# A change to a kernel

A Trainium2 kernel in raw Bass. Each change is traced through the code before it is run; then its result is given, and at the end why.

## The inputs

From the reference program:

~~~python
D_MODEL = 1024
BATCH = 1
SEQ = 128
DEPTH = 2
DEC_BATCH = 1
DEC_SEQ = 512
PAST_LEN = 128
GRID_W = 64
N_MIXERS = 2
N_MLA_LAYERS = (DEPTH + 1) // 2
N_NAT_LAYERS = DEPTH // 2
MLA_HEADS = 16
MLA_NOPE_DIM = 64
MLA_ROPE_DIM = 32
MLA_V_DIM = 64
MLA_Q_LORA = 384
MLA_KV_LORA = 256
MLA_IN_DIM = MLA_Q_LORA + MLA_KV_LORA + MLA_ROPE_DIM
MLA_SCALE = (MLA_NOPE_DIM + MLA_ROPE_DIM) ** -0.5
ROPE_THETA = 10000.0
NAT_HEADS = 16
NAT_HEAD_DIM = D_MODEL // NAT_HEADS
NAT_SCALE = NAT_HEAD_DIM ** -0.5
WIN_H = 8
WIN_W = 16
Q_COLS = WIN_W
K_COLS = 2 * WIN_W
N_COL_BLOCKS = GRID_W // Q_COLS
N_EXPERTS = 16
N_GROUPS = 4
EXPERTS_PER_GROUP = N_EXPERTS // N_GROUPS
TOPK_GROUPS = 1
TOP_K = 2
D_EXPERT = 256
Q_BLOCK = 128
NORM_EPS = 1e-6
NEG_INF = -1e30
kernel_name = 'hybrid_mla_natten_grouped_moe_diffusion_step'
~~~

The reference program's inputs, by name, type and shape:

~~~text
x_prompt: float32 [1, 128, 1024]
x_sample: float32 [1, 512, 1024]
cache_mla_ckv: float32 [1, 1, 128, 256]
cache_mla_krope: float32 [1, 1, 128, 32]
cache_nat_k: float32 [1, 1, 128, 16, 64]
cache_nat_v: float32 [1, 1, 128, 16, 64]
c: float32 [1, 1024]
c_ctx: float32 [1024]
w_ada: float32 [2, 1024, 6144]
b_ada: float32 [2, 6144]
norm_mix: float32 [2, 1024]
norm_ffn: float32 [2, 1024]
norm_final: float32 [1024]
mla_w_in: float32 [1, 1024, 672]
mla_q_norm: float32 [1, 384]
mla_w_uq: float32 [1, 384, 1536]
mla_kv_norm: float32 [1, 256]
mla_w_ukv: float32 [1, 256, 2048]
mla_w_o: float32 [1, 1024, 1024]
nat_w_qkv: float32 [1, 1024, 3072]
nat_rpb: float32 [1, 16, 15, 31]
nat_w_o: float32 [1, 1024, 1024]
w_router: float32 [1024, 16]
router_bias: float32 [16]
moe_w_gate: float32 [2, 16, 1024, 256]
moe_w_up: float32 [2, 16, 1024, 256]
moe_w_down: float32 [2, 16, 256, 1024]
~~~

## The kernel

This version passes the check below. Parts that the changes do not touch are left out, as marked.

~~~python
from contextlib import ExitStack
import numpy as np
import concourse.bass as bass
from concourse import mybir
F32 = mybir.dt.float32
I32 = mybir.dt.int32
U32 = mybir.dt.uint32
ALU = mybir.AluOpType
ACT = mybir.ActivationFunctionType
AXX = mybir.AxisListType.X
P = 128
D = 1024
# ... lines 13 to 16 left out
DEPTH = 2
# ... lines 18 to 25 left out
E, G4, DE = 16, 4, 256
# ... lines 27 to 34 left out
XTILES = 9
MAXT = E + XTILES
TILES = MAXT + 2
STAT = E - 1
# ... lines 39 to 68 left out
        at = C_MASK + n * LOCAL
# ... lines 70 to 98 left out
def build(nc, a, o):
    with ExitStack() as ctx:
# ... lines 101 to 105 left out
        X = sb("resid", NT * D)
# ... lines 107 to 117 left out
        rt = sb("route", 1340 + 96)
        rti = sb("slot_of", 6 * NT, P, U32)
        rtx = sb("tiles", 40, 1, I32)
        wrt = sb("wrouter", KD * E)
        info = sb("info", 30)
        rbias = rt[:, 1420:1436]
# ... lines 124 to 141 left out
        def bank(b, n=512, at=0):
            return PS[:, b * 512 + at:b * 512 + at + n]
# ... lines 144 to 157 left out
        PTm = [R[:, 0:1408], rt[:, 0:1408]]
        ckc = R[:, 5376:5632]
        acc = [R[:, 4864 + c * 512:4864 + (c + 1) * 512] for c in range(2)]
        ropet = rt[:, 0:1024].rearrange("p (n h x i) -> p n h x i", n=4, h=H, x=2)
# ... lines 162 to 177 left out
        yb = [big(13568 + i * D, D) for i in range(2)]
        grow = big(512, D)
# ... lines 180 to 184 left out
        tok_at, gate_at = info[:, 0:STAT], info[:, STAT:2 * STAT]
        place = big(9344, 2 * NT * P).rearrange("p (q n) -> p q n", n=P)
        in_tile = big(10624, 2 * NT * TILES).rearrange("p (q n) -> p q n", n=TILES)
        paid = big(10896, 4 * NT * TILES).rearrange("p (q x n) -> p q x n", x=2, n=TILES)
# ... lines 189 to 202 left out
        upto_M = [rt[:, MZ:MZ + E]] + [big(6400 + t * E, E) for t in range(NT - 1)]
# ... lines 204 to 225 left out
        def upto(norm, tiles):
            return NORMS.index(norm) * NT + tiles
        def hcol(norm, tiles):
            return upto(norm, tiles) + (3 if norm != "m0" else 0)
        def turned(norm, halves):
            return {"m0": 0, "f0": NT, "m1": 3 * NT, "f1": 4 * NT}[norm] + halves
        def plain(norm, tiles):
            return ("m0", "m1", "fin").index(norm) * NT + tiles
        def hrow(norm, tiles):
            return STORED.index(norm) * NT + tiles
# ... lines 236 to 266 left out
        rr_lt, rr_lc, rr_lg, rr_sg, rr_m, rr_cnt, rr_tot, rr_tab, rr_hot, rr_info = (sem(n) for n in (
# ... lines 268 to 272 left out
        e_gw, e_dw, e_gi, e_ys = ([[sem(f"moe{l}_{n}{i}") for i in range(2)] for l in range(DEPTH)] for n in (
# ... lines 274 to 278 left out
        (e_tr, e_ta, e_td, e_gu, e_sg, e_ga, e_ac, e_at, e_ae, e_dn, e_gr, e_yd) = (
            [sem(f"moe{l}_{n}") for l in range(DEPTH)] for n in (
                "rowsT", "rowsT_act", "rowsT_dve", "gateup", "sigmoid", "silu", "acts", "actsT", "actsT_sbuf",
                "down", "gate_rows", "y_rows"))
# ... lines 283 to 352 left out
        def _(sp):
            sp.dma_start(vecs[0:16, :], a["cond"]).then_inc(s_vec, 16)
            sp.dma_start(const[:, :], a["const"][:, 0:NCONST]).then_inc(s_const, 16)
            def static_load(g, n):
# ... lines 357 to 360 left out
                if slot == 3:
                    half = src.shape[1] // 2
                    sp.dma_start(R[:, 0:half], src[:, 0:half]).then_inc(w_in[slot], 16)
                    sp.dma_start(R[:, half:2 * half], src[:, half:]).then_inc(w_half, 16)
# ... lines 365 to 383 left out
            for l in range(DEPTH):
# ... lines 385 to 387 left out
                def load_dn(n):
                    b = n % 4
                    sp.dma_start(DN[b], a["down"][l][EXPERT[n]]).then_inc(d_in[b], 16)
# ... lines 391 to 421 left out
                for n in range(5, STAT):
                    sp.wait_ge(e_gu[l], n - 4)
                    load_gu(n)
                    sp.wait_ge(e_dn[l], n - 4)
                    load_dn(n - 1)
                sp.wait_ge(rr_tab, l + 1)
                trips = sp.value_load(rtx[0:1, 31:32], min_val=1, max_val=5)
                with sp.Fori(0, trips) as i:
                    free = sp.value_load(rtx[0:1, bass.ds(i + MAXT, 1)], min_val=11, max_val=21)
                    for j in range(2):
                        dn = sp.value_load(rtx[0:1, bass.ds(i * 2 + (STAT - 1 + j), 1)], min_val=0, max_val=E - 1)
                        gu = sp.value_load(rtx[0:1, bass.ds(i * 2 + (STAT + j), 1)], min_val=0, max_val=E - 1)
                        sp.wait_ge(e_dn[l], free + j)
                        sp.dma_start(DN[2 + j], a["down"][l][bass.ds(dn, 1)]).then_inc(e_dw[l][j], 16)
                        sp.wait_ge(e_gu[l], free + (j + 1))
# ... lines 437 to 442 left out
                sp.wait_ge(e_dn[l], trips * 2 + (STAT - 2))
                last = sp.value_load(rtx[0:1, bass.ds(trips * 2 + (STAT - 1), 1)], min_val=0, max_val=E - 1)
                sp.dma_start(DN[2], a["down"][l][bass.ds(last, 1)]).then_inc(e_dw[l][0], 16)
# ... lines 446 to 458 left out
        def _(pool):
            chain = [0]
            def link(ins):
                chain[0] += 1
                ins.then_inc(s_pool, 1)
                pool.wait_ge(s_pool, chain[0])
# ... lines 465 to 503 left out
            for l in range(DEPTH):
                for r in range(2):
                    rows = slice(TOK + r * P, TOK + (r + 1) * P)
# ... lines 507 to 513 left out
            def rotate(src, dst, t, nh):
# ... lines 515 to 523 left out
                return pool.tensor_tensor(dst[:, :, :, 1, :], tm[2], tm[3], ALU.add)
# ... lines 525 to 547 left out
            def attention_1():
# ... lines 549 to 554 left out
                def bias_masks(h):
                    pool.wait_ge(b_in[h % 4], 48 * (h // 4 + 1) + 16)
                    for n, v in enumerate((0, 2)):
                        mask = const[:, C_MASK + n * LOCAL:C_MASK + (n + 1) * LOCAL]
                        b = biasb[h % 4][:, v, P:]
                        pool.tensor_tensor(b, b, mask, ALU.add).then_inc(b_ok, 1)
# ... lines 561 to 566 left out
                for j in range(2):
                    pool.wait_ge(g_ea, AT_EA["vproj"] + 9)
                    pool.wait_ge(g_ed, AT_ED["vproj"] + 1)
                    cols = slice(j * 512, (j + 1) * 512)
# ... lines 571 to 576 left out
            pay = rt[:, 1290:1310]
            for l in range(DEPTH):
# ... lines 579 to 594 left out
                pool.wait_ge(rr_info, 2 * l + 1)
                rows_of(first_tok, 1)
                pool.wait_ge(rr_info, 2 * l + 2)
                rows_of(tok_at[:, 2:3], 0)
                def add_rows(token, par):
                    pool.indirect_dma_start(xD[l], bass.IndirectOffsetOnAxis(ap=token.bitcast(U32), axis=0),
                                            yb[par], None, compute_op=ALU.add).then_inc(e_ys[l][par], 16)
                def last_token(n):
                    return last_tok[:, n:n + 1]
                def add_static(n):
                    pool.wait_ge(e_yd[l], n + 1)
# ... lines 606 to 618 left out
                trips = pool.value_load(rtx[0:1, 31:32], min_val=1, max_val=5)
                with pool.Fori(0, trips) as i:
# ... lines 621 to 624 left out
                    for par in range(2):
                        pool.wait_ge(e_gi[l][par], i * 16 + 16 * (8 + par))
                        pool.wait_ge(e_ys[l][par], i * 16 + 16 * 7)
# ... lines 628 to 637 left out
                    for j in range(2):
                        pool.wait_ge(e_yd[l], i * 2 + (STAT + j))
                        pool.wait_ge(e_ys[l][1 - j], landed + (0, 16)[j])
# ... lines 641 to 643 left out
        def _(pe):
            def transpose(dst, src, n=P):
                return pe.transpose(dst, src, const[0:n, C_ID:C_ID + n])
            def transpose_halves(dst, src, at):
                for r in range(2):
                    rows = slice(64 * r, 64 * r + 64)
# ... lines 650 to 717 left out
            M = [rt[:, MZ + t * E:MZ + (t + 1) * E] for t in range(NT)]
            def counts(l, t):
# ... lines 720 to 724 left out
                pe.matmul(bank(7, E, t * E), tri, M[t], start=(t == 0), stop=True).then_inc(rr_cnt, 1)
            def router_columns(l):
                pe.wait_ge(r_g, 96 * l + 32)
                pe.transpose(bank(6, 32, 6 * E), f_rows, const[0:32, C_ID:C_ID + 32]).then_inc(rr_cnt, 1)
            def shift_logits(l):
                pe.wait_ge(rr_tot, 2 * l + 1)
                pe.matmul(bank(6, 2 * E, 6 * E), ones, latG[:, 416:416 + 2 * E], start=True, stop=True).then_inc(rr_cnt, 1)
            def totals(l):
                pe.wait_ge(rr_tot, 2 * l + 2)
                pe.matmul(bank(2, E, E), ones, upto_M[NT - 1], start=True, stop=True).then_inc(rr_cnt, 1)
            def sums_below(l):
                pe.matmul(bank(7, E, (NT - 1) * E), ones, upto_M[NT - 2], start=True, stop=False)
            def tile_tables(l):
                pe.wait_ge(rr_hot, 7 * l + 7)
                for n in range(2 * NT):
                    ins = pe.matmul(bank(6, 2 * TILES), place[:, n, :], paid[:, n], start=(n == 0), stop=(n == 2 * NT - 1))
                ins.then_inc(rr_cnt, 1)
            def first_rows(l, tiles, halves=(0, 1)):
                for t in tiles:
# ... lines 744 to 753 left out
            def first_tokens(l):
# ... lines 755 to 757 left out
                ins.then_inc(rr_cnt, 1)
# ... lines 759 to 962 left out
                            ins = pe.matmul(bank(4 + j), OT[:, k, t * P:(t + 1) * P], w[j][:, k, :], start=(k == 0), stop=(k == KD - 1))
                        ins.then_inc(g_mm, 1)
                        if u == 0:
                            shift_logits(l)
                        if j == 0 and t:
                            if l == 0:
                                mod_transpose(11 + t)
                            logit_parts(l, t - 1)
                    if l == 0 and t < 4:
                        ada(1, t)
                row_transposes(l, NT - 1, 0)
                counts(l, NT - 2)
                first_rows(l, (0,), (0,))
                row_transposes(l, NT - 1, 1)
                first_rows(l, (0,), (1,))
                logit_parts(l, NT - 1)
                first_rows(l, (1,))
                logits(l, NT - 1)
                first_rows(l, (2, NT - 2))
                sums_below(l)
                counts(l, NT - 1)
                totals(l)
                first_rows(l, (NT - 1,)).then_inc(e_tr[l], 1)
                first_tokens(l)
            def moe(l):
                trips = None
                def rows_T(par, gi):
                    pe.wait_ge(e_gi[l][par], gi)
                    for c in range(KD):
                        ins = transpose(bank(3, P, c * P), gat[par][:, c * P:(c + 1) * P])
                    ins.then_inc(e_tr[l], 1)
# ... lines 994 to 1004 stand in the diff
                    pe.wait_ge(e_ac[l], ready)
# ... lines 1006 to 1012 stand in the diff
                        pe.wait_ge(e_yd[l], free)
                    w = DN[b].rearrange("p (k n) -> p k n", k=2)
# ... lines 1015 to 1021 stand in the diff
                        tile_tables(l)
                    rows_T((n + 1) % 2, 16 * (n // 2 + 1))
                    if n:
                        b = (n - 1) % 4
                        down(b, d_in[b], 16 * (DNS[b] * l + (n - 1) // 4 + 1), n, n - 1 or None)
                    acts_T(n + 1)
                pe.wait_ge(rr_tab, l + 1)
                trips = pe.value_load(rtx[0:1, 31:32], min_val=1, max_val=5)
                with pe.Fori(0, trips) as i:
                    gateup(0, e_gw[l][0], i * 16 + 16, i * 2 + (STAT + 1))
                    rows_T(0, i * 16 + 16 * 8)
                    down(2, e_dw[l][0], i * 16 + 16, i * 2 + STAT, i * 2 + (STAT - 1))
                    acts_T(i * 2 + (STAT + 1))
                    gateup(1, e_gw[l][1], i * 16 + 16, i * 2 + (STAT + 2),
                           lambda: down(3, e_dw[l][1], i * 16 + 16, i * 2 + (STAT + 1), i * 2 + STAT))
                    rows_T(1, i * 16 + 16 * 9)
# ... lines 1038 to 1057 stand in the diff
            out_projection(0)
            moe(0)
            def v_unit(u):
                t, j = WIN[u]
                gemm_unit("vproj", u, 512, KD, lambda k: hT[:, k, t * P:(t + 1) * P], lambda k: wv[j][:, k, :])
            x_transposes("m1", 0)
            x_transposes("m1", 1)
            wv = [w_(w_wait(pe, "qkv", 0, 4), KD, 512)]
            for u, (t, j) in enumerate(WIN):
                if u == 2:
                    wv.append(w_(w_wait(pe, "qkv", 0, 5), KD, 512))
                pe.wait_ge(n_ta, hcol("m1", t + 1))
                pe.wait_ge(n_td, hcol("m1", t + 1))
                if u == 0:
                    pe.wait_ge(c_sum, 3)
                v_unit(u)
# ... lines 1074 to 1080 stand in the diff
            for c in range(KD):
                ins = transpose(bank(0, P, c * P), kcr[:, c * P:(c + 1) * P])
            ins.then_inc(kc_tr, 1)
            for n, u in enumerate(QK):
                if n % 4 == 0:
                    w = w_(w_wait(pe, "qkv", 0, u // 4), KD, 512)
                if n == 1:
                    pe.wait_ge(kc_ta, 1)
                if n >= 2:
                    pe.wait_ge(qk_ea, n - 1)
                b = (2, 0)[n % 2]
                m = u % 4
                for n0, n1, bb in ((0, 512, b), (512, 640, b + 1)):
                    for k in range(KD):
                        ins = pe.matmul(bank(bb, n1 - n0), w[:, k, m * P:(m + 1) * P], hT[:, k, n0:n1], start=(k == 0), stop=(k == KD - 1))
                ins.then_inc(qk_mm, 1)
                if n in ADA_QK:
                    ada_summed(7 + ADA_QK.index(n))
                if n == 8:
                    pe.wait_ge(qk_ea, 8)
                    for c in range(KD):
                        ins = transpose(bank(4, P, c * P), kT[:, c, 512:640])
                    ins.then_inc(kc_tr, 1)
            def nat_scores(w):
                p, i = divmod(w, NT)
                t = ORDER[i]
                if w >= 2:
                    pe.wait_ge(a_mx, 2 * NW + 2 * w - 2)
                    if (w - 2) % NT == 0:
                        pe.wait_ge(a_ex, 2 * NW + 2 * w - 2)
                at = 2 * (w % 2)
                half = [slice(64 * par, 64 * par + 64) for par in range(2)]
                if t < CTX:
                    for par in range(2):
                        pe.matmul(bank(at + par, LOCAL), qT[half[par], p, t * P:(t + 1) * P], kT[half[par], p, KEY0[t]:KEY0[t] + LOCAL],
                                  start=True, stop=True)
                for par in range(2):
                    lhs = qT[half[par], p, t * P:(t + 1) * P]
                    if t < CTX:
                        ins = pe.matmul(bank(at + par, P, LOCAL), lhs, kcT[half[par], p, :], start=True, stop=True)
                    else:
                        ins = pe.matmul(bank(at + par, P), lhs, kT[half[par], p, 512:640], start=True, stop=True)
# ... lines 1123 to 1134 left out
                        ins = transpose_halves(PS, Pn[w % 3][par][:, c * P:(c + 1) * P], at + c * 64)
                    ins.then_inc(a_pt, 1)
            def nat_pv(w):
                p, i = divmod(w, NT)
                t = ORDER[i]
                pe.wait_ge(a_pa, NW + w + 1)
                pe.wait_ge(a_pd, NW + w + 1)
                if w >= 2:
                    pe.wait_ge(a_o, NW + w - 1)
                vals = [[nv[:, 0], nv[:, 1], nvc], [nvs[:, 0], nvs[:, 1], nvc], [nvs[:, 1], nvs[:, 2], nvc],
                        [nv[:, 2], nv[:, 3], nvc], [nv[:, 4]]][t]
                for c, v in enumerate(vals):
                    for par in range(2):
                        h = 2 * p + par
                        at = (par * (len(vals) + 1) + c) * P
                        ins = pe.matmul(pv_at(1, w)[64 * par:64 * par + 64],
                                        v[:, h * VD:(h + 1) * VD], PTn[w % 2][:, at:at + P],
                                        start=(c == 0), stop=(c == len(vals) - 1))
                ins.then_inc(a_pv, 1)
            pe.wait_ge(qk_ea, 16)
            pe.wait_ge(kc_ta, 2)
            pe.wait_ge(g_ea, AT_EA["vproj"] + 9)
            pe.wait_ge(g_ed, AT_ED["vproj"] + 1)
            for w in range(NW + 3):
                if w < NW:
                    nat_scores(w)
                if w == 3:
                    pe.wait_ge(vs_in, 192)
                if 2 <= w < NW + 2:
                    nat_pT(w - 2)
                if w >= 3:
# ... lines 1166 to 1172 stand in the diff
            def link(ins):
                chain[0] += 1
                ins.then_inc(s_act, 1)
                act.wait_ge(s_act, chain[0])
            def rms(s, t):
                i = NORMS.index(s)
                ss, sd = (st[:, n + 5 * i:n + 5 * i + 5] for n in (0, 25))
                link(act.activation((HM if s == "m1" else HB)[t], x_(t), ACT.Square, accum_out=ss[:, t:t + 1]))
                act.activation(sd[:, t:t + 1], ss[:, t:t + 1], ACT.Sqrt, scale=1.0 / D, bias=const[:, C_EPS:C_EPS + 1]).then_inc(n_sd, 1)
            def warm(func):
                act.activation(st[:, 140:141], const[:, C_EPS:C_EPS + 1], func)
            def f_stage(l):
                s = f"f{l}"
                def store(t):
                    act.wait_ge(n_hd, 2 * hrow(s, t + 1))
                    act.dma_start(hD[l][t * P:(t + 1) * P, :], HB[t]).then_inc(n_st, 16)
                def columns(t):
                    act.wait_ge(n_tr, turned(s, 2 * t + 1))
                    act.activation(hT[:, 0:4, t * P:(t + 1) * P], bank(0).rearrange("p (c n) -> p c n", c=4), ACT.Copy).then_inc(n_ta, 1)
                def scores(t):
                    act.wait_ge(rr_ls, NT * l + t + 1)
                    sc = rt[:, t * E:(t + 1) * E]
                    act.activation(sc, sc, ACT.Sigmoid).then_inc(rr_sg, 1)
                def parts(t):
                    act.wait_ge(rr_lt, NT * l + t + 1)
                    act.activation(lgT[t % 2], bank(3, P, t % 2 * P), ACT.Copy).then_inc(rr_lc, 1)
                warm(ACT.Sqrt)
                for t in range(NT):
                    if t:
                        columns(t - 1)
                        store(t - 1)
# ... lines 1204 to 1343 left out
            def moe(l):
                def rows_T(ready, b=3):
                    act.wait_ge(e_tr[l], ready)
                    act.activation(gatT[:, 0:4, :], bank(b).rearrange("p (c n) -> p c n", c=4), ACT.Copy).then_inc(e_ta[l], 1)
                def sigmoid(ready, free):
                    act.wait_ge(e_gu[l], ready)
                    if free is not None:
                        act.wait_ge(e_ga[l], free)
# ... lines 1352 to 1357 left out
                trips = act.value_load(rtx[0:1, 31:32], min_val=1, max_val=5)
                with act.Fori(0, trips) as i:
# ... lines 1360 to 1363 left out
                for par in range(2):
                    act.wait_ge(e_ys[l][par], trips * 16 + 16 * 7)
# ... lines 1366 to 1369 left out
                for par in range(2):
                    act.wait_ge(e_gi[l][par], trips * 16 + 16 * 8)
# ... lines 1372 to 1422 left out
        def _(dve):
            chain = [0]
            def link(ins):
                chain[0] += 1
                ins.then_inc(s_dve, 1)
                dve.wait_ge(s_dve, chain[0])
            def tt(dst, x, y, op):
                return dve.tensor_tensor(dst, x, y, op)
# ... lines 1431 to 1454 left out
            def mod_columns(i):
# ... lines 1456 to 1462 left out
                ins = tt(dst, src, vecT[:, at + 4 * j:at + 4 * j + 4].unsqueeze(1).to_broadcast([P, 2, 4]), ALU.add)
                if j >= 2:
                    link(ins)
                    gain = vecT[:, at + 16 + k0:at + 20 + k0].unsqueeze(1).to_broadcast([P, 2, 4])
                    ins = dve.scalar_tensor_tensor(out=dst, in0=dst, scalar=1.0, in1=gain, op0=ALU.add, op1=ALU.mult)
                ins.then_inc(m_md, 1)
            def ada_sums(i):
                w = w_(w_wait(dve, "ada", 1, i - 12), KD, 512)
                dve.wait_ge(m_mm, i)
                for k in range(KD):
                    for c in range(2):
# ... lines 1474 to 1477 left out
                        else:
                            dve.wait_ge(m_acc, n - 1)
                            dve.scalar_tensor_tensor(out=acc[c], in0=w[:, k, :], scalar=by, in1=acc[c], op0=ALU.mult, op1=ALU.add).then_inc(m_acc, 1)
            def ada_rows(i):
# ... lines 1482 to 1487 left out
                ins = tt(modrow[:, :], PS[:, ada_out_at(i):ada_out_at(i) + P], adab[:, 0:P], ALU.add)
                if i % 12 in (8, 9):
                    link(ins)
                    ins = dve.scalar_tensor_tensor(out=modrow[:, :], in0=modrow[:, :], scalar=1.0, in1=adab[:, P:2 * P], op0=ALU.add, op1=ALU.mult)
# ... lines 1492 to 1498 left out
            tt(condT[:, :].rearrange("p (k c) -> p c k", c=2), vecT[:, 0:16].rearrange("p (c k) -> p c k", c=2),
# ... lines 1500 to 1507 left out
            def modulated(ks):
                for c0, c1 in ((0, 256), (256, 512), (512, 640)):
                    for k in ks:
                        c = c0 // 512
                        h = hT[:, k, c0:c1]
                        ins = dve.tensor_scalar(h, h, mod[:, 1, c, k:k + 1], mod[:, 0, c, k:k + 1], ALU.mult, ALU.add)
# ... lines 1514 to 1611 left out
            def pT_out(l, w, dst, src):
                g = NW * l + w
                dve.wait_ge(a_pt, 2 * g + 2)
                if w >= 2:
                    dve.wait_ge(a_o, g - 1)
                dve.tensor_copy(dst, src).then_inc(a_pd, 1)
            def o_out(l, w):
                p, i = divmod(w, NT)
                t = ORDER[i]
                dve.wait_ge(a_pv, NW * l + w + 1)
                tt(OT[:, p, t * P:(t + 1) * P], pv_at(l, w), rinv_row(l, w), ALU.mult).then_inc(a_o, 1)
            for w in range(NW + 2):
                p, i = divmod(w, NT)
                if w < NW:
                    if i == 2 and p + 1 < H // 2:
                        k_half(p + 1)
                    n = 640 if i else P
                    for par in range(2):
                        if par and i == (1 if p else 0):
                            ada_rows(4 + p)
                        dve.wait_ge(a_s, 2 * w + par + 1)
                        if w >= 2:
                            dve.wait_ge(a_ex, 2 * w + par - 3)
                        at = 100 + 2 * (w % 2) + par
                        dve.tensor_reduce(st[:, at:at + 1], bank(2 * par, n), AXX, ALU.max, negate=True).then_inc(a_mx, 1)
                if 1 <= w <= NW:
                    pT_out(0, w - 1, *mla_blocks(w - 1, 1))
                if w >= 2:
                    o_out(0, w - 2)
                if w < NW:
                    rinv(0, w)
# ... lines 1643 to 1656 stand in the diff
                        dve.tensor_scalar(at[:, r::2].bitcast(U32), toks[:, STAT - 1 + r::2], spare, 2048.0, ALU.min, ALU.add)
                dve.tensor_copy(last[:, 1], gates[:, STAT - 1:]).then_inc(e_tab[l], 1)
            def f_stage(l):
                s = f"f{l}"
                i = NORMS.index(s)
                rs = st[:, 50 + 5 * i:55 + 5 * i]
                def v3(at, n=80, t=NT):
                    return rt[:, at:at + n].rearrange("p (t e) -> p t e", t=t)
                sc, bi, tm, pos = (v3(c) for c in (0, 80, 560, 640))
                oh = [v3(320), v3(400)]
                M = v3(MZ)
                two = rs_[:, 0:16].rearrange("p (g j) -> p g j", j=4)
                behind = rt[:, 160:240].rearrange("p (t g j) -> p t g j", t=NT, j=4)
                gm = rt[:, 240:260].rearrange("p (t g) -> p t g", t=NT)
                even = rt[:, 720:784].rearrange("p (g i j) -> p g i j", g=G4, i=4)
                ahead = rt[:, 784:912].rearrange("p (g i j) -> p g i j", g=G4, i=4)
                g_a, key = rs_[:, 16:20], rs_[:, 20:24]
                mx, km = rs_[:, 48:49], rs_[:, 49:50]
# ... lines 1675 to 1681 stand in the diff
                total = bank(2, E, E)
                def reduce(dst, src, op):
                    return dve.tensor_reduce(dst, src, AXX, op)
                def x_half(t, j):
                    u = 2 * t + j
                    dve.wait_ge(g_mm, AT_MM[f"wo{l}"] + u + 1)
                    tt(tmpw[j], bank(4 + j), row(4 + t // CTX)[:, j * 512:(j + 1) * 512], ALU.mult).then_inc(g_ed, 1)
                    dve.wait_ge(g_ed, AT_ED[f"wo{l}"] + u + 1)
                    xs = x_(t)[:, j * 512:(j + 1) * 512]
                    tt(xs, xs, tmpw[j], ALU.add).then_inc(x_rdy, 1)
                def h_scaled(t, j):
                    if j == 0:
                        rstd(s, t)
                        if t == 0:
                            dve.wait_ge(r_ab, 80 * (l + 1))
                        dve.wait_ge(n_rs, upto(s, t + 1))
                    n = slice(j * 512, (j + 1) * 512)
                    return dve.scalar_tensor_tensor(out=HB[t][:, n], in0=x_(t)[:, n], scalar=rs[:, t:t + 1], in1=row(t // CTX)[:, n],
                                                    op0=ALU.mult, op1=ALU.mult)
                def h_shifted(t, j):
                    n = slice(j * 512, (j + 1) * 512)
                    tt(HB[t][:, n], HB[t][:, n], row(2 + t // CTX)[:, n], ALU.add).then_inc(n_hd, 1)
                def h_rows(t):
                    for j in range(2):
                        link(h_scaled(t, j))
                        h_shifted(t, j)
                def columns(t):
                    dve.wait_ge(n_tr, turned(s, 2 * t + 2))
                    dve.tensor_copy(hT[:, 4:8, t * P:(t + 1) * P], bank(1).rearrange("p (c n) -> p c n", c=4)).then_inc(n_td, 1)
                def parts(t):
                    dve.wait_ge(rr_lt, NT * l + t + 1)
                    dve.tensor_copy(lgT[t % 2], bank(3, P, t % 2 * P)).then_inc(rr_lc, 1)
                def logits_out(t):
                    dve.wait_ge(rr_lg, NT * l + t + 1)
                    dve.scalar_tensor_tensor(out=sc[:, t, :], in0=bank(6, E, t * E), scalar=rs[:, t:t + 1], in1=lbias[:, t // CTX],
                                             op0=ALU.mult, op1=ALU.add).then_inc(rr_ls, 1)
                def choose(t):
# ... lines 1719 to 1721 left out
                    link(tt(bi[:, t, :], sc[:, t, :], rbias, ALU.add))
# ... lines 1723 to 1725 left out
                    link(tt(even, other, mine, ALU.is_equal))
                    tt(ahead[:, :, :, 0:4], other, mine, ALU.is_gt)
                    link(tt(ahead[:, :, :, 4:8], even, rk[:, K_TIE:K_TIE + 16].rearrange("p (i j) -> p i j", j=4).unsqueeze(1).to_broadcast([P, G4, 4, 4]),
                            ALU.mult))
                    place_in = behind[:, t]
                    link(reduce(place_in, ahead, ALU.add))
                    link(dve.scalar_tensor_tensor(out=two, in0=place_in, scalar=2.0, in1=b, op0=ALU.is_lt, op1=ALU.mult))
                    link(reduce(g_a, two, ALU.add))
                    link(reduce(mx, g_a, ALU.max))
                    link(dve.scalar_tensor_tensor(out=key, in0=g_a, scalar=mx, in1=first, op0=ALU.is_equal, op1=ALU.mult))
                    link(reduce(km, key, ALU.max))
# ... lines 1737 to 1741 left out
                    elif t == NT - 1:
                        ins.then_inc(rr_m, 1)
                        dve.wait_ge(rr_m, (NT + 1) * (l + 1))
                        tt(upto_M[t], upto_M[t - 1], M[:, t, :], ALU.add).then_inc(rr_tot, 1)
                    else:
                        link(ins)
                        tt(upto_M[t], upto_M[t - 1], M[:, t, :], ALU.add).then_inc(rr_m, 1)
                def first_places(t):
                    dve.wait_ge(rr_cnt, 10 * l + max(t + 3, 4))
                    link(dve.scalar_tensor_tensor(out=u2[:, t], in0=rank[:, t, 0:EXPERT[1] + 1:EXPERT[1]], scalar=1.0, in1=M[:, t, 0:EXPERT[1] + 1:EXPERT[1]], op0=ALU.add, op1=ALU.mult))
                    dve.tensor_scalar(hot[0][:, t, :], rk[:, K_IOTA:K_IOTA + P], u2[:, t, 0:1], None, ALU.is_equal).then_inc(rr_hot, 1)
                dve.memset(bank(3, 2 * P), 0.0).then_inc(rr_m, 1)
                dve.wait_ge(rr_cnt, 10 * l + 1)
# ... lines 1755 to 1757 left out
                for c in range(2):
                    tt(wrf[:, c], router, f_col[:, c, 1].unsqueeze(2).to_broadcast([P, KD, E]), ALU.mult)
                    link(tt(latG[:, 0:P].rearrange("p (k e) -> p k e", e=E), router, f_col[:, c, 0].unsqueeze(2).to_broadcast([P, KD, E]), ALU.mult))
                    link(reduce(wsum[:, c], latG[:, 0:P].rearrange("p (k e) -> p e k", e=E), ALU.add))
                dve.nop().then_inc(rr_tot, 1)
                dve.wait_ge(r_g, 96 * l + 64)
                for t in range(NT):
# ... lines 1765 to 1770 left out
                    if t == 0:
                        dve.wait_ge(rr_cnt, 10 * l + 2)
# ... lines 1773 to 1801 left out
                link(dve.scalar_tensor_tensor(out=rt[:, 320:400].rearrange("p (n j) -> p n j", j=4), in0=rt[:, 160:240].rearrange("p (n j) -> p n j", j=4),
                                              scalar=1.0, in1=every, op0=ALU.is_lt, op1=ALU.mult))
                link(tt(oh[1], M, oh[0], ALU.subtract))
                dve.wait_ge(rr_cnt, 10 * l + 8)
                w3 = wide[:, 0:E * 4].rearrange("p (e j) -> p e j", j=4)
                link(tt(w3, total.unsqueeze(2).to_broadcast([P, E, 4]), rk[:, K_STEP:K_STEP + 4].unsqueeze(1).to_broadcast([P, E, 4]), ALU.is_gt))
                link(reduce(ext, w3, ALU.add))
                w4 = wide.rearrange("p (e f) -> p e f", f=E)
                link(tt(w4, rk[:, K_LT:K_LT + E * E].rearrange("p (e f) -> p e f", f=E), ext.unsqueeze(1).to_broadcast([P, E, E]), ALU.mult))
                link(reduce(base, w4, ALU.add))
                incl = rt[:, 1032:1048]
                tt(incl, base, ext, ALU.add)
                dve.wait_ge(e_tr[l], 1)
                dve.tensor_copy(gatT[:, 4:8, :], bank(5).rearrange("p (c n) -> p c n", c=4)).then_inc(e_td[l], 1)
                dve.wait_ge(n_st, stored(s))
                info_out(l)
                for c in range(2):
                    link(tt(tm, oh[c], sc, ALU.mult))
                    link(reduce(sm[4 + c], tm, ALU.add))
                link(tt(sm[6], sm[4], sm[5], ALU.add))
                link(dve.reciprocal(sm[7], sm[6]))
                for c in range(2):
                    tt(sm[10 + c], sm[4 + c], sm[7], ALU.mult)
                link(dve.scalar_tensor_tensor(out=base, in0=base, scalar=float(P), in1=rk[:, K_BASE:K_BASE + E], op0=ALU.mult, op1=ALU.add))
                link(dve.scalar_tensor_tensor(out=pos, in0=rank, scalar=float(P), in1=base.unsqueeze(1).to_broadcast([P, NT, E]),
                                              op0=ALU.is_ge, op1=ALU.mult))
                link(tt(pos, pos, rank, ALU.add))
                link(tt(pos, pos, const[:, C_T128:C_T128 + E].unsqueeze(1).to_broadcast([P, NT, E]), ALU.add))
                for c in range(2):
                    link(tt(tm, oh[c], pos, ALU.mult))
                    link(reduce(sm[8 + c], tm, ALU.add))
                n = 2 * NT
                link(dve.tensor_copy(rti[:, 0:n], rt[:, 960:970]))
                dve.tensor_scalar(rti[:, n:2 * n], rti[:, 0:n], 7, None, ALU.logical_shift_right)
                link(dve.tensor_scalar(rti[:, 2 * n:], rti[:, 0:n], P - 1, None, ALU.bitwise_and))
                link(dve.tensor_scalar(at, rti[:, n:], 1.0, None, ALU.add))
                link(tt(in_tile, rk[:, K_IOTA:K_IOTA + TILES].unsqueeze(1).to_broadcast([P, n, TILES]),
                        at[:, 0:n].unsqueeze(2).to_broadcast([P, n, TILES]), ALU.is_equal))
                for c in range(2):
                    q = slice(c * NT, (c + 1) * NT)
                    tt(paid[:, q, 0], in_tile[:, q], pay2.unsqueeze(2).to_broadcast([P, NT, TILES]), ALU.mult)
# ... lines 1843 to 1848 stand in the diff
                link(dve.tensor_copy(tx[:, 32:37], const[0:1, C_LANDED:C_LANDED + 5]))
# ... lines 1850 to 1868 stand in the diff
                    dve.scalar_tensor_tensor(out=actv, in0=sig, scalar=gate, in1=bank(0, DE, DE),
                                             op0=ALU.mult, op1=ALU.mult).then_inc(e_ac[l], 1)
                def acts_T(ready):
                    dve.wait_ge(e_at[l], ready)
                    dve.tensor_copy(actT, bank(5, DE).rearrange("p (c n) -> p c n", c=2)).then_inc(e_ae[l], 1)
                def gate_rows(token, first, second):
                    tok = token.bitcast(U32)
                    dve.tensor_scalar(rs_[:, 120:121], tok, float(CTX * P), None, ALU.is_lt)
                    dve.tensor_scalar(rs_[:, 121:122], tok, float(CTX * P), None, ALU.is_ge).then_inc(e_gr[l], 1)
                    dve.wait_ge(e_gr[l], first)
                    dve.tensor_scalar(grow, row(4), rs_[:, 120:121], None, ALU.mult).then_inc(e_gr[l], 1)
                    dve.wait_ge(e_gr[l], second)
                    dve.scalar_tensor_tensor(out=grow, in0=row(5), scalar=rs_[:, 121:122], in1=grow, op0=ALU.mult, op1=ALU.add).then_inc(e_gr[l], 1)
                def y_out(ready, gates, par, free):
                    dve.wait_ge(e_dn[l], ready)
                    dve.wait_ge(e_gr[l], gates)
                    if free is not None:
                        dve.wait_ge(e_ys[l][par], free)
# ... lines 1887 to 1901 stand in the diff
                trips = dve.value_load(rtx[0:1, 31:32], min_val=1, max_val=5)
# ... lines 1903 to 1914 stand in the diff
                    dve.wait_ge(e_gr[l], i * 8 + (base + 6))
                    dve.tensor_copy(moved, last[:, :, 2:13]).then_inc(e_gr[l], 1)
                    dve.wait_ge(e_gr[l], i * 8 + (base + 7))
                    dve.tensor_copy(last[:, :, 0:11], moved).then_inc(e_gr[l], 1)
                dve.wait_ge(e_gr[l], trips * 8 + base)
                gate_rows(last[:, 0, 0:1], trips * 8 + (base + 1), trips * 8 + (base + 2))
                link(dve.tensor_scalar(rs_[:, 122:123], last[:, 0, 0:1].bitcast(U32), 1.0, None, ALU.add))
# ... lines 1922 to 1928 stand in the diff
                tt(x_(t), x_(t), part_at(l, t), ALU.add).then_inc(c_sum, 1)
            f_stage(0)
            moe(0)
            ada_rows(16)
            x_sum(0, 0)
            def v_out(u):
                dve.wait_ge(g_mm, AT_MM["vproj"] + u + 1)
                t, j = WIN[u]
                dve.tensor_copy(nv[:, t, j * 512:(j + 1) * 512], bank(5)).then_inc(g_ed, 1)
            for t in range(NT + 1):
                if t < NT - 1:
                    x_sum(0, t + 1)
                if t < NT:
                    rstd("m1", t)
                    dve.wait_ge(n_rs, upto("m1", t + 1))
                    at = 50 + 5 * NORMS.index("m1") + t
                    dve.tensor_scalar(HM[t], x_(t), st[:, at:at + 1], None, ALU.mult).then_inc(n_ha, 1)
                if t == NT:
                    v_out(1)
                if t >= 1:
                    v = t - 1
                    dve.wait_ge(n_tr, turned("m1", v + 1))
                    for k in range(4, 8):
                        ins = dve.tensor_scalar(hT[:, k, v * P:(v + 1) * P], bank(2 * (v % 2) + 1, P, (k - 4) * P),
                                                mod[:, 1, v // CTX, k:k + 1], mod[:, 0, v // CTX, k:k + 1], ALU.mult, ALU.add)
                    ins.then_inc(n_td, 1)
            for i in range(17, 24):
                ada_sums(i)
                ada_rows(i)
            for w in range(NW + 3):
                if w < NW:
                    p, i = divmod(w, NT)
                    t = ORDER[i]
                    for par in range(2):
# ... lines 1963 to 1968 left out
                        if t < CTX:
# ... lines 1970 to 1975 left out
                            dve.tensor_tensor_reduce(out=Pn[w % 3][par].rearrange("p (k a) -> p k a", a=ROWS),
                                                     in0=bank(2 * (w % 2) + par, 384).rearrange("p (k a) -> p k a", a=ROWS), in1=bias,
                                                     scale=1.0, scalar=-3 * NEG, op0=ALU.add, op1=ALU.min, accum_out=neg).then_inc(a_mx, 1)
                        else:
                            dve.tensor_reduce(neg, bank(2 * (w % 2) + par, P), AXX, ALU.min).then_inc(a_mx, 1)
# ... lines 1981 to 1989 left out
def kernel(**inputs):
# ... lines 1991 to 2000 left out
    down = a["moe_w_down"].reshape(DEPTH, E, 2, P, D).transpose(0, 1, 3, 2, 4)
# ... lines 2002 to 2005 left out
    arrays = {
# ... lines 2007 to 2018 left out
        "down": down.reshape(DEPTH, E, P, 2 * D),
# ... lines 2020 to 2032 left out
    ins = {n[3:]: nc.dram_tensor(n, v.shape, F32, kind="ExternalInput").ap() for n, v in arrays.items()}
# ... lines 2034 to 2041 left out
~~~

## The check

Each version is built for the chip and then run in the instruction-level simulator with its race detector on. The run must end, and the outputs must be finite and agree with the reference within bounds. A version can fail by a data race, a semaphore race, a deadlock, NaN or inf, wrong values, a read of memory that it has not written, or a refusal by the build. The simulator fills memory that was never written with NaN and refuses most reads of bytes that still belong to an earlier tile.

## Change 1, to the kernel above

~~~diff
--- before.py
+++ after.py
@@ -994,11 +994,12 @@
                 def gateup(b, w_in_, w_ready, rows_ready, between=None):
                     pe.wait_ge(w_in_, w_ready)
                     pe.wait_ge(e_ta[l], rows_ready)
-                    pe.wait_ge(e_td[l], rows_ready)
                     w = GU[b].rearrange("p (k n) -> p k n", k=KD)
                     for k in range(KD):
                         if k == 2 and between is not None:
                             between()
+                        if k == 4:
+                            pe.wait_ge(e_td[l], rows_ready)
                         ins = pe.matmul(bank(0), gatT[:, k, :], w[:, k, :], start=(k == 0), stop=(k == KD - 1))
                     ins.then_inc(e_gu[l], 1)
                 def acts_T(ready):
@@ -1006,7 +1007,7 @@
                     for c in range(2):
                         ins = transpose(bank(5, P, c * P), actv[:, c * P:(c + 1) * P])
                     ins.then_inc(e_at[l], 1)
-                def down(b, w_in_, w_ready, tiles, free):
+                def down(b, w_in_, w_ready, tiles, free, by_halves=False):
                     pe.wait_ge(w_in_, w_ready)
                     pe.wait_ge(e_ae[l], tiles)
                     if free is not None:
@@ -1015,7 +1016,8 @@
                     for n in range(2):
                         for k in range(2):
                             ins = pe.matmul(bank(1 + n), actT[:, k, :], w[:, k, n * 512:(n + 1) * 512], start=(k == 0), stop=(k == 1))
-                    ins.then_inc(e_dn[l], 1)
+                        if n or by_halves:
+                            ins.then_inc(e_dn[l], 1)
                 for n in range(STAT):
                     gateup(n % 5, u_in[n % 5], 16 * (3 * l + n // 5 + 1), n + 1)
                     if n == 0:
@@ -1038,20 +1040,21 @@
                     acts_T(i * 2 + (STAT + 2))
                 if l == 0:
                     ada(1, 4)
-                down(2, e_dw[l][0], trips * 16 + 16, trips * 2 + STAT, trips * 2 + (STAT - 1))
-                pe.wait_ge(e_dn[l], trips * 2 + STAT)
+                down(2, e_dw[l][0], trips * 16 + 16, trips * 2 + STAT, trips * 2 + (STAT - 1), True)
                 pe.wait_ge(e_ta[l], trips * 2 + (STAT + 1))
                 pe.wait_ge(e_td[l], trips * 2 + (STAT + 1))
                 pe.wait_ge(e_yd[l], trips * 2 + STAT)
                 pe.wait_ge(e_sel, l + 1)
                 for t in range(4):
-                    last_part(l, t)
-            def last_part(l, t):
+                    last_part(l, t, lambda: pe.wait_ge(e_yd[l], trips * 2 + (STAT + 1)))
+            def last_part(l, t, second_half):
                 if l == 0 and t == 3:
                     pe.wait_ge(m_cp, 17)
                 if t == 4:
                     pe.wait_ge(c_sum, (4, NT + 1)[l])
                 for n in range(2):
+                    if n and t == 0:
+                        second_half()
                     ins = pe.matmul(part_at(l, t)[:, n * 512:(n + 1) * 512], at_token[:, t * P:(t + 1) * P], yb[0][:, n * 512:(n + 1) * 512],
                                     start=True, stop=True)
                 ins.then_inc(c_part, 1)
@@ -1074,7 +1077,7 @@
                 if u < 3:
                     x_transposes("m1", u + 2)
                 if u == 0:
-                    last_part(0, 4)
+                    last_part(0, 4, None)
                 if u in (5, 8):
                     ada_summed(5 + (5, 8).index(u))
             pe.wait_ge(kc_in, 32)
@@ -1166,7 +1169,7 @@
                     nat_pv(w - 3)
             out_projection(1)
             moe(1)
-            last_part(1, 4)
+            last_part(1, 4, None)
         @block.scalar
         def _(act):
             chain = [0]
@@ -1643,14 +1646,15 @@
             def info_out(l):
                 dve.wait_ge(rr_cnt, 10 * l + 9)
                 dve.tensor_scalar(first_tok.bitcast(U32), bank(6, 1), const[:, C_SPARE:C_SPARE + 1], 2048.0, ALU.min, ALU.add).then_inc(rr_info, 1)
+            def gates_out(l):
+                dve.wait_ge(rr_cnt, 10 * (l + 1))
+                link(dve.tensor_copy(gate_at, bank(6, STAT, TILES)))
             def tables_out(l):
-                dve.wait_ge(rr_cnt, 10 * (l + 1))
                 toks, gates = bank(6, TILES), bank(6, TILES, TILES)
                 for r in range(2):
                     spare = const[:, C_SPARE + r:C_SPARE + r + 1]
                     ins = dve.tensor_scalar(tok_at[:, r::2].bitcast(U32), toks[:, r:STAT:2], spare, 2048.0, ALU.min, ALU.add)
                 ins.then_inc(rr_info, 1)
-                link(dve.tensor_copy(gate_at, gates[:, 0:STAT]))
                 for at in (last_tok[:, 2:15], last[:, 0]):
                     for r in range(2):
                         spare = const[:, C_SPARE + r:C_SPARE + r + 1]
@@ -1675,7 +1679,7 @@
                 u2 = rs_[:, 50:60].rearrange("p (t e) -> p t e", t=NT)
                 sm = [rt[:, 920 + 5 * n:925 + 5 * n] for n in range(12)]
                 ext, base = (rt[:, 1000 + 16 * n:1016 + 16 * n] for n in range(2))
-                tx, cmp_, at = rt[0:1, 1100:1140], rt[0:1, 1140:1284], rt[:, 1290:1310]
+                at = rt[:, 1290:1310]
                 wide = big(2048, 256)
                 first = rk[:, K_FIRST:K_FIRST + G4]
                 rank = bank(7, 80).rearrange("p (t e) -> p t e", t=NT)
@@ -1843,6 +1847,8 @@
                 tt(paid[:, :, 1], in_tile, rt[:, 970:980].unsqueeze(2).to_broadcast([P, n, TILES]), ALU.mult)
                 tt(place, rk[:, K_IOTA:K_IOTA + P].unsqueeze(1).to_broadcast([P, n, P]),
                    at[:, n:].unsqueeze(2).to_broadcast([P, n, P]), ALU.is_equal).then_inc(rr_hot, 1)
+            def tile_list():
+                incl, tx, cmp_ = rt[:, 1032:1048], rt[0:1, 1100:1140], rt[0:1, 1140:1284]
                 link(dve.memset(tx, 0.0))
                 link(dve.tensor_copy(tx[:, 0:E], const[0:1, C_I16:C_I16 + E]))
                 link(dve.tensor_copy(tx[:, MAXT:MAXT + 5], const[0:1, C_FREE:C_FREE + 5]))
@@ -1850,19 +1856,20 @@
                 cm = cmp_.rearrange("p (x e) -> p x e", x=XTILES)
                 link(tt(cm, incl[0:1, :].unsqueeze(1).to_broadcast([1, XTILES, E]),
                         const[0:1, C_X9:C_X9 + XTILES].unsqueeze(2).to_broadcast([1, XTILES, E]), ALU.is_le))
-                link(reduce(tx[:, E:MAXT], cm, ALU.add))
+                link(dve.tensor_reduce(tx[:, E:MAXT], cm, AXX, ALU.add))
                 link(dve.tensor_scalar(tx[:, E:MAXT], tx[:, E:MAXT], float(E - 1), None, ALU.min))
                 link(dve.tensor_scalar(cmp_[:, 0:4], const[0:1, C_EVEN:C_EVEN + 4], incl[0:1, E - 1:E], None, ALU.is_le))
-                link(reduce(cmp_[:, 4:5], cmp_[:, 0:4], ALU.add))
+                link(dve.tensor_reduce(cmp_[:, 4:5], cmp_[:, 0:4], AXX, ALU.add))
                 link(dve.tensor_scalar(tx[:, 31:32], cmp_[:, 4:5], 1.0, None, ALU.add))
                 dve.tensor_copy(rtx[:, :], tx).then_inc(rr_tab, 1)
             def moe(l):
                 def rows_T(ready):
                     dve.wait_ge(e_tr[l], ready)
                     dve.tensor_copy(gatT[:, 4:8, :], bank(4).rearrange("p (c n) -> p c n", c=4)).then_inc(e_td[l], 1)
-                def acts(gate, ready, free):
+                def acts_1(ready):
                     dve.wait_ge(e_sg[l], ready)
                     tt(sig, sig, bank(0, DE), ALU.mult).then_inc(e_ga[l], 1)
+                def acts(gate, ready, free):
                     dve.wait_ge(e_ga[l], ready)
                     if free is not None:
                         dve.wait_ge(e_at[l], free)
@@ -1887,15 +1894,23 @@
                     tt(yb[par][:, 0:512], bank(1), grow[:, 0:512], ALU.mult)
                     tt(yb[par][:, 512:], bank(2), grow[:, 512:], ALU.mult).then_inc(e_yd[l], 1)
                 dve.wait_ge(r_g, 96 * (l + 1))
-                tables_out(l)
                 for n in range(STAT):
                     if n == 2:
                         dve.wait_ge(e_tab[l], 1)
+                    acts_1(n + 1)
+                    if n == 0:
+                        gates_out(l)
                     acts(gate_at[:, n:n + 1], n + 1, n or None)
+                    if n == 0:
+                        tables_out(l)
                     rows_T(n + 2)
                     if n:
                         y_out(n, 3 * n, (n - 1) % 2, (n - 1) // 2 * 16 or None)
                     acts_T(n + 1)
+                    if n == 1:
+                        tile_list()
+                    if n == 0:
+                        dve.wait_ge(rr_info, 2 * l + 2)
                     if n < STAT - 1:
                         gate_rows(tok_at[:, n:n + 1], 3 * n + 1, 3 * n + 2)
                 base = 3 * (STAT - 1)
@@ -1903,12 +1918,14 @@
                 with dve.Fori(0, trips) as i:
                     dve.wait_ge(e_gr[l], i * 8 + base)
                     gate_rows(last[:, 0, 0:1], i * 8 + (base + 1), i * 8 + (base + 2))
+                    acts_1(i * 2 + (STAT + 1))
                     acts(last[:, 1, 1:2], i * 2 + (STAT + 1), i * 2 + STAT)
                     rows_T(i * 2 + (STAT + 2))
                     acts_T(i * 2 + (STAT + 1))
                     y_out(i * 2 + STAT, i * 8 + (base + 3), 0, i * 16 + 16 * 7)
                     gate_rows(last[:, 0, 1:2], i * 8 + (base + 4), i * 8 + (base + 5))
                     y_out(i * 2 + (STAT + 1), i * 8 + (base + 6), 1, i * 16 + 16 * 7)
+                    acts_1(i * 2 + (STAT + 2))
                     acts(last[:, 1, 2:3], i * 2 + (STAT + 2), i * 2 + (STAT + 1))
                     rows_T(i * 2 + (STAT + 3))
                     acts_T(i * 2 + (STAT + 2))
@@ -1922,7 +1939,12 @@
                 link(tt(rs_[:, 123:128], rs_[:, 122:123].to_broadcast([P, NT]), const[:, C_E128:C_E128 + NT], ALU.subtract))
                 tt(at_token.rearrange("p (t n) -> p t n", t=NT), rk[:, K_IOTA:K_IOTA + P].unsqueeze(1).to_broadcast([P, NT, P]),
                    rs_[:, 123:128].unsqueeze(2).to_broadcast([P, NT, P]), ALU.is_equal).then_inc(e_sel, 1)
-                y_out(trips * 2 + STAT, trips * 8 + (base + 3), 0, trips * 16 + 16 * 7)
+                dve.wait_ge(e_gr[l], trips * 8 + (base + 3))
+                dve.wait_ge(e_ys[l][0], trips * 16 + 16 * 7)
+                for n in range(2):
+                    half = slice(n * 512, (n + 1) * 512)
+                    dve.wait_ge(e_dn[l], trips * 2 + (STAT + n))
+                    tt(yb[0][:, half], bank(1 + n), grow[:, half], ALU.mult).then_inc(e_yd[l], 1)
             def x_sum(l, t):
                 dve.wait_ge(c_part, NT * l + t + 1)
                 dve.wait_ge(c_in[t], 16 * (l + 1))
~~~

### Trace

1. Hunks in order.
   - PE `gateup`: the `e_td` wait moves from the top to `k == 4` (gatT chunks 4-7, bank 0).
   - PE `down`: `by_halves` adds an `e_dn` increment after bank 1.
   - PE tail of `moe`: last `down` by halves, own `e_dn` wait removed, `last_part` takes a second wait on `e_yd`; two callers pass `None`.
   - DVE `gates_out` split from `tables_out` (bank 6, gate_at, `rr_cnt`).
   - DVE f_stage loses `tx`, `cmp_`; the list becomes `tile_list` (rt 1032:1284, rtx, `rr_tab`).
   - DVE `acts` split into `acts_1` and `acts`.
   - DVE `moe` reorders these calls and adds a wait on `rr_info`.
   - DVE tail: `y_out` opened into halves with two `e_yd` increments.

2. Moved `e_td` wait, data side. Chunks 0-3 of gatT come from ACT (`e_ta`), still waited at the top. Chunks 4-7 come from DVE `gatT[:, 4:8, :]`, first read at k=4, after the wait. The first transposes to follow, `rows_T((n + 1) % 2, ...)` into banks 3 and 4, come after the whole gateup, so both copies have read those banks. Bank 5, read by DVE for `e_td` 1, is next written by `acts_T(1)`, also after k=4.

3. Did the early `e_td` wait also keep bank 0 safe? DVE reads bank 0 in `acts_1` and, as `bank(0, DE, DE)`, in `acts`, whose completion increments `e_ac`. PE runs `acts_T(n)` in trip n-1, with `pe.wait_ge(e_ac[l], ready)`, before `gateup(n)`. For n=1 that is `e_ac` >= 1; for n=7, 7; in the loop, `acts_T(i * 2 + (STAT + 1))` precedes `gateup(1)`. ACT's sigmoid read lies upstream through `e_sg`. For n=0 the printed bank 0 reader is ACT `columns`, before the `e_ta` 1 that stays at the top. So `e_ac` carries bank 0.

4. `between` at k=2 now runs `down(3, ...)` before the `e_td` wait. It writes banks 1 and 2 and waits `e_dw`, `e_ae` >= 2i+16 and `e_yd` >= 2i+15. DVE's order in the loop is acts, rows_T, acts_T, y_out: all of these come without needing PE's later k. Bank 0's open sum is untouched, as the Trainium skill's PSUM page has `first_mm` clear only its own bank. No cycle.

5. Counts of the last tile, STAT=15. `e_dn` before it: 14 static downs (n=1..14) plus 2·trips. By halves it reaches 2·trips+15, then 2·trips+16. DVE waits `trips * 2 + (STAT + n)`, that is 15 and 16: exact. `e_yd` before it: 14 + 2·trips; the halves give 15 and 16. PE waits 15 before n=0 and 16 before n=1 of t=0. For trips=1: `e_dn` 16, 17, 18 and `e_yd` 16, 17, 18, with waits 17 and 18. Pool's largest printed `e_yd` wait is 2(trips-1)+16 = 2·trips+14, and SP's printed `e_dn` wait is 2·trips+13: unaffected. Only one engine increments each semaphore.

6. Banks in the last tile. DVE reads bank 1 while PE writes bank 2, distinct banks. Then `last_part` t=0, n=0 writes the first half of `part_at(l, 0)` while DVE may read bank 2. Is that half in bank 2? The definition is left out. Printed users fit t=0 in banks 0 and 1: `x_transposes("m1", 0)`, whose DVE readers use banks `2 * (v % 2) + 1`, comes first, and `c_sum` >= 3 is asked before v_unit writes bank 5. No printed line puts it in bank 2. n=1 and t=1..3 follow `e_yd` 2·trips+16, after both reads.

7. Removed `pe.wait_ge(e_dn[l], trips * 2 + STAT)`. The `e_yd` waits imply the matching `e_dn`, and PE matmuls complete in program order per the Trainium skill's TensorE page. yb[0] half 0 is written before `e_yd` 15 and half 1 before 16; the n=0 matmul reads only columns 0:512. `at_token` still comes under `e_sel`. grow is final under `e_gr` >= trips*8+base+3, and yb[0]'s old DMA under `e_ys`, both kept before the halves. Left-out SP lines after the last load might wait on `e_dn`; nothing printed shows one.

8. `gates_out` and `tables_out`. At n=0 DVE runs `acts_1(1)`, needing `e_sg` 1 from gateup(0); then waits `rr_cnt` 10(l+1), raised by PE `tile_tables`, issued after gateup(0) and needing only `rr_hot` 7l+7. PE then asks `rows_T(1, ...)` on the first_tok gather (`rr_info` 2l+1, raised in f_stage), and at `acts_T(1)` for `e_ac` 1, which DVE supplies after gate_at. No ring. gate_at is written, linked, then read by `acts`.

9. tok_at: does `gate_rows` at n=0 read it too early? `tables_out` increments `rr_info` to 2l+2 on the second op; DVE is strict FIFO, and `dve.wait_ge(rr_info, 2 * l + 2)` stands before `gate_rows(tok_at[:, 0:1], ...)`. It replaces the ordering the removed link gave. Pool's gather of tok_at[:, 2:3] has its own wait. `last` remains under `e_tab` at n==2. Bank 6 is still unread-only: the next printed PE work on it is past the static loop, far behind these reads.

10. `tile_list`. Inputs: incl in rt 1032:1048, a separate block from ext and base (1000:1032), so the later rewrite of base leaves it. Its write was followed by many links. tx is 1100:1140, cmp_ 1140:1284, below at/pay at 1290. Printed moe code writes none of these columns; homes of sig and actv are left out. Names `tt`, `link`, `const` and `dve` are in the block's scope; `reduce`, local to f_stage, became `dve.tensor_reduce`. The list ends in `rr_tab` l+1.

11. Late `rr_tab`: SP asks for it after static loads needing `e_gu` and `e_dn` only up to 10; PE after its static loop. DVE reaches `tile_list` at n=1 after `acts_T(2)`, needing none of those. DVE itself does `value_load` of rtx with no `rr_tab` wait: is the copy complete? `gate_rows(tok_at[:, 1:2], 4, 5)` follows and DVE waits on its own later `e_gr` increments, so the FIFO copy has finished. rtx of layer 0 is overwritten later than before.

12. `acts_1` split: the Fori copies keep `e_sg`/`e_ga` values 2i+16 and 2i+17. sig is next overwritten by a sigmoid that needs `e_gu` of the following gateup, issued after `e_ac`. No link was put inside a Fori, so chain counts stay static.

13. Weighing. No fault follows from printed lines. The riskiest new access is `last_part` t=0, n=0 running while DVE reads bank 2 and writes yb[0]'s second half; the wait on `e_yd` 2·trips+15, the column split and `second_half` close it, given t=0 away from bank 2. The remaining doubt is left-out waits on `e_dn` or `e_yd` that took the old final value as complete. The forecast is a pass.

Verdict before the run: it passes the check (chance of passing: 85 in 100).

### Result

The version passed the check.

## Why change 1 passed

A near version failed with a data race:

~~~text
RaceCondition: Single-core race (core 0)
READ(info) without proper synchronization with prior op WRITE(info) which is DVE instruction #544, but this READ is only synchronized with DVE instructions through #543.
Prior Instruction I-10635 : DVE TensorScalarPtr out=[dt.uint32@info_set:[[30, 128], [2, 8]]] in=[dt.float32@PS_set+3072:[[4096, 128], [2, 8]], dt.float32@const_set+257:[[1083, 128], [1, 1]], 2048] op0=AluOpType.min reverse0=False op1=AluOpType.add reverse1=False apply_transpose=False is_tensor_scalar_addr=False is_scalar_tensor_tensor=False is_tensor_tensor_scan=False negate_second_output=False 
[cut]
~~~

From that version to this one:

~~~diff
--- before.py
+++ after.py
@@ -1910,4 +1910,6 @@
                     if n == 1:
                         tile_list()
+                    if n == 0:
+                        dve.wait_ge(rr_info, 2 * l + 2)
                     if n < STAT - 1:
                         gate_rows(tok_at[:, n:n + 1], 3 * n + 1, 3 * n + 2)
~~~

The change drops the `link` that used to follow the two `tok_at` writes: the `gate_at` copy moves ahead, into `gates_out`. `tables_out` at n = 0 now ends without a DVE wait that covers them. Neither of the next two waits covers them: `dve.wait_ge(e_tr[l], ready)` in `rows_T(2)` follows the gather of `first_tok`, and `dve.wait_ge(e_at[l], ready)` in `acts_T(1)` descends from `e_ac` 1, raised by `acts` just before `tables_out`.

That fits the near run. The write it names, #544, takes `PS_set+3072` (bank 6) with step 2 and 8 elements, puts uint32 at the start of `info`, and uses `ALU.min` and `ALU.add`. This is the r = 0 write of `tok_at[:, r::2]`. Ordering reaches only #543, likely the last op of `acts`. The reader is cut from the message; likely it is `gate_rows(tok_at[:, 0:1], 1, 2)` on DVE.

The two lines that differ close it. `ins.then_inc(rr_info, 1)` sits on the r = 1 write, so `rr_info` at 2l + 2 covers both in-order writes before the read.

The rule comes from the message, and the Trainium skill's VectorE page agrees: a VectorE read after a VectorE write, with no explicit drain between them, needs a semaphore wait. That page also says one intervening DVE op removed the stale read it measured; several intervene here. Harm of the near version on a chip: not run.

The trace in hindsight. The forecast was right. Step 9 decided it: it asked whether `gate_rows` at n = 0 reads `tok_at` too early and closed it with the added wait on `rr_info` 2l + 2, noting that the removed link had given that order. The near run confirms it. The last-tile counts recount: 14 + 2·trips before it, then 2·trips + 15 and 2·trips + 16.

Step 13 named the split `last_part` as riskiest; the `tok_at` read is where the near version broke. Step 6 inferred the place of `part_at(l, 0)` from its users, and steps 7 and 10 rested on left-out lines (SP waits, homes of `sig` and `actv`). The pass settles these for the simulator.

To carry over. When a change moves a self-wait away from the end of a block of VectorE writes, check that each later VectorE read of those bytes still follows an explicit drain, or a wait that descends from an increment on the write itself or on a later VectorE compute instruction (not on a trailing nop). A wait that descends from an earlier VectorE op does not cover it.
